# A change to a kernel

A Trainium2 kernel in Tile for eight cores. Each change is traced through the code before it is run; then its result is given, and at the end why.

## The inputs

From the reference program:

~~~python
D_MODEL = 1024
BATCH = 1
SEQ = 1024
DEPTH = 2
GRID_W = 64
CTX_LEN = 256
N_MIXERS = 4
EPS = 1e-6
ROPE_THETA = 10000.0
Q_BLOCK = 128
FNET_GROUPS = 8
FNET_GROUP_DIM = D_MODEL // FNET_GROUPS
DIFF_HEAD_DIM = 64
DIFF_HEADS = D_MODEL // (2 * DIFF_HEAD_DIM)
HGRN_EXPAND = 128
HGRN_HEADS = D_MODEL // HGRN_EXPAND
HGRN_HEAD_V = D_MODEL // HGRN_HEADS
HGRN_FORGET_DIM = HGRN_HEADS * HGRN_EXPAND
HGRN_CHUNK = 64
GQA_HEAD_DIM = 128
GQA_Q_HEADS = D_MODEL // GQA_HEAD_DIM
GQA_KV_HEADS = 2
GQA_GROUP = GQA_Q_HEADS // GQA_KV_HEADS
D_FF = -(-8 * D_MODEL // (3 * 256)) * 256
N_FNET_LAYERS = len(range(0, DEPTH, N_MIXERS))
N_DIFF_LAYERS = len(range(1, DEPTH, N_MIXERS))
N_HGRN_LAYERS = len(range(2, DEPTH, N_MIXERS))
N_GQA_LAYERS = len(range(3, DEPTH, N_MIXERS))
kernel_name = 'hybrid_interleaved_dit_trunk'
_drawn_inputs = setup_float32
def setup_float32(seed: int = 0) -> dict:
    key = jax.random.key(0)
    ks = iter(jax.random.split(key, 32))
    D = D_MODEL
    def nrm(shape, scale):
        return jax.random.normal(next(ks), shape, jnp.float32) * scale
    def gain(shape):
        return 1.0 + nrm(shape, 0.05)
    return {
        'x': nrm((BATCH, SEQ, D), 1.0),
        'c': nrm((BATCH, D), 1.0),
        'ctx': nrm((BATCH, CTX_LEN, D), 1.0),
        'c_ctx': nrm((D,), 1.0),
        'w_ada': nrm((DEPTH, D, 6 * D), 0.5 * D ** -0.5),
        'b_ada': nrm((DEPTH, 6 * D), 0.02),
        'norm_gain': gain((DEPTH, 2, D)),
        'ffn_w_in': nrm((DEPTH, D, 2 * D_FF), D ** -0.5),
        'ffn_w_out': nrm((DEPTH, D_FF, D), D_FF ** -0.5),
        'fnet_w_out': nrm((N_FNET_LAYERS, D, D), D ** -0.5),
        'fnet_b_out': nrm((N_FNET_LAYERS, D), 0.02),
        'diff_w_in': nrm((N_DIFF_LAYERS, D, 3 * D), D ** -0.5),
        'diff_q_gain': gain((N_DIFF_LAYERS, 2, DIFF_HEAD_DIM)),
        'diff_k_gain': gain((N_DIFF_LAYERS, 2, DIFF_HEAD_DIM)),
        'diff_lambda': nrm((N_DIFF_LAYERS, 4, DIFF_HEAD_DIM), 0.1),
        'diff_subln_gain': gain((N_DIFF_LAYERS, 2 * DIFF_HEAD_DIM)),
        'diff_w_out': nrm((N_DIFF_LAYERS, D, D), D ** -0.5),
        'hgrn_w_in': nrm((N_HGRN_LAYERS, D, 5 * D), D ** -0.5),
        'hgrn_lower_bound': nrm((2, DEPTH, HGRN_FORGET_DIM), 1.0),
        'hgrn_norm_gain': gain((N_HGRN_LAYERS, HGRN_HEAD_V)),
        'hgrn_w_out': nrm((N_HGRN_LAYERS, D, D), D ** -0.5),
        'gqa_w_in': nrm((N_GQA_LAYERS, D, (GQA_Q_HEADS + 2 * GQA_KV_HEADS) * GQA_HEAD_DIM), D ** -0.5),
        'gqa_q_gain': gain((N_GQA_LAYERS, GQA_HEAD_DIM)),
        'gqa_k_gain': gain((N_GQA_LAYERS, GQA_HEAD_DIM)),
        'gqa_w_out': nrm((N_GQA_LAYERS, D, D), D ** -0.5),
    }
def setup_float32(seed=0):
    import zlib
    import numpy as np
    out = dict(_drawn_inputs(seed))
    spreads = {}
    factors = {'fnet_b_out': 8.0,
     'diff_q_gain': 8.0,
     'diff_k_gain': 8.0,
     'diff_lambda': 4.231,
     'diff_subln_gain': 5.649}
    for name, (base, spread) in spreads.items():
        noise = np.random.default_rng([zlib.crc32(name.encode()), seed]).standard_normal(out[name].shape)
        drawn = base * np.exp(spread * noise) if base else spread * noise
        out[name] = __import__('jax').numpy.asarray(drawn.astype(out[name].dtype))
    for name, factor in factors.items():
        out[name] = (out[name] * factor).astype(out[name].dtype)
    return out
def setup_inputs():
    return {k: jnp.asarray(v).astype(jnp.bfloat16) for k, v in setup_float32(0).items()}
~~~

## The kernel

This version passes the check below. Parts that the changes do not touch are left out, as marked.

~~~python
import math
from contextlib import ExitStack
import numpy as np
import concourse.bass as bass
from concourse import mybir
BF = mybir.dt.bfloat16
F16 = mybir.dt.float16
F32 = mybir.dt.float32
ACTF = mybir.ActivationFunctionType
ALU = mybir.AluOpType
AX = mybir.AxisListType
GROUPS = [list(range(8))]
D = 1024
FF = 2816
EPS = 1e-6
LAM_INIT = 0.8 - 0.6 * math.exp(-0.3)
# ... lines 17 to 26 stand in the diff
    ae = 2 * np.pi * ((n * 2 * r) % 1024) / 1024
    ao = 2 * np.pi * ((n * (2 * r + 1)) % 1024) / 1024
    ce, se, co, so = np.cos(ae), np.sin(ae), np.cos(ao), np.sin(ao)
# ... lines 30 to 40 left out
def _rope_tables():
# ... lines 42 to 47 left out
    S = sin[:, d % 32].T * np.where(d < 32, -1.0, 1.0)[:, None]
    return np.concatenate([C, S], 1).astype(np.float16)
def kernel(tc, ins, outs):
    nc = tc.nc
    pid = nc.partition_id()
    V, S, PE, GP = nc.vector, nc.scalar, nc.tensor, nc.gpsimd
    dft_d = nc.inline_tensor(_dft_tables(), name="dft_tab")
    c16_d = nc.inline_tensor(_const16(), name="c16_tab")
# ... lines 56 to 80 stand in the diff
                (recv,) = cc.sems
                inc = cc.remote_dma_broadcast_einops(dst, src, remote_sem=recv, rearrange=pat)
                cc.wait_inc(recv, inc, acquire=[dst])
        def ag(dst, src, pat="R p f -> S p R f"):
            with tc.collective(replica_groups=GROUPS, shared_outs=[dst], sems=1) as cc:
# ... lines 86 to 101 stand in the diff
        eps = P.tile([128, 1], F32, name="eps")
        V.memset(eps[:], EPS)
        identb = P.tile([128, 128], BF, name="identb")
        onesb = P.tile([128, 128], BF, name="onesb")
        V.memset(onesb[:], 1.0)
        blkb = P.tile([128, 128], BF, name="blkb")
# ... lines 108 to 114 stand in the diff
        cond = P.tile([128, 8, 2], F16, name="cond")
        HALF = ((0, 96), (96, 160))
        psF = es.enter_context(ExitStack())
        PSB = [psF.enter_context(tc.psum_pool(name="psF", bufs=1)), 5]
        def mm():
            return PSB[0].tile([128, 512], F32, name="mm", tag="mm", bufs=PSB[1])
        def tpt(dt):
            return PSB[0].tile([128, 2048 // mybir.dt.size(dt)], dt, name="tp", tag="tp", bufs=2)
# ... lines 123 to 129 stand in the diff
                for k in range(8):
                    PE.matmul(ps[:, 2 * t:2 * t + 2], wada[t // 3][:, k, (t % 3) * 128:(t % 3 + 1) * 128], cond[:, k, :], start=k == 0, stop=k == 7)
            own = P.tile([128, 6, 2], F32, name=f"modown{i}")
            V.tensor_tensor(own[:], ps[:, 0:12].rearrange("p (t w) -> p t w", w=2),
                            vecs[:, 56 + 6 * i:62 + 6 * i].unsqueeze(2).broadcast_to([128, 6, 2]), op=ALU.add)
            ag(mods[i][:].rearrange("p (r t) w -> p r (t w)", r=8), own[:].rearrange("p t w -> p (t w)"))
        def scale_of(i, j):
            a = P.tile([128, 8, 2], F32, name=f"a{i}{j}")
            sc = mods[i][:, (3 * j + 1) * 8:(3 * j + 2) * 8, :]
            g = vecs[:, 16 + (2 * i + j) * 8:24 + (2 * i + j) * 8].unsqueeze(2).broadcast_to([128, 8, 2])
            V.scalar_tensor_tensor(a[:], sc, 1.0, g, op0=ALU.add, op1=ALU.mult)
            return a
        def shift_of(i, j):
# ... lines 143 to 176 stand in the diff
            if hf == 0:
                V.scalar_tensor_tensor(x[:, 64:96], ps[:, 64:96], gate[:, m, 1:2], x[:, 64:96], op0=ALU.mult, op1=ALU.add)
        hT = P.tile([128, 8, 160], F16, name="hT")
        with tc.tile_pool(name="fnet", bufs=1) as FP:
            xcol = FP.tile([128, 8, 128], BF, name="xcol")
# ... lines 182 to 193 stand in the diff
            S.activation(junk[:], xown[:], ACTF.Square, accum_out=ssx[:])
            ssall = FP.tile([128, 8, 1], F32, name="ssall")
            ag(ssall[:], ssx[:])
# ... lines 197 to 217 stand in the diff
            for t in range(4):
                V.tensor_scalar(xn[:, t, :], xcol[:, 4 + t, :], rst[:, 4 + t:5 + t], None, op0=ALU.mult)
                V.scalar_tensor_tensor(xs[:, t, :], xcol[:, t, :], rst[:, t:t + 1], xn[:, t, :], op0=ALU.mult, op1=ALU.add)
# ... lines 221 to 228 left out
            for t in range(2):
                PE.matmul(pc[:, 0:256], xn[:, 8 + t, :], tab[:, t, 0, ::2], start=t == 0, stop=t == 1)
            xp2 = tpt(BF)
# ... lines 232 to 242 stand in the diff
            for w, n in ((0, 1024), (1, 256)):
                h = n // 2
                c0 = 1.0 / math.sqrt(n * 128.0)
# ... lines 246 to 262 left out
            for w, h in ((0, 512), (1, 128)):
# ... lines 264 to 268 left out
                if w == 0:
                    V.tensor_copy(yA4[:, 0:4, :, 0:64], lo[:].rearrange("p (s a t) -> p s a t", s=4, a=2))
                    S.copy(yA4[:, 4:8, :, 0:64], hi[:][:, ::-1].rearrange("p (s a t) -> p s a t", s=4, a=2))
                else:
                    V.tensor_copy(yA4[:, 0:4, 0, 64:96], lo[:, 0:h].rearrange("p (s t) -> p s t", s=4))
# ... lines 274 to 280 stand in the diff
            V.tensor_tensor(xT[:, :, 0:64], xT[:, :, 0:64], gb[:, :, 0:1].broadcast_to([128, 8, 64]), op=ALU.add)
# ... lines 282 to 323 stand in the diff
        rope = Q.tile([128, 2, 1024], F16, name="rope")
        rows2 = Q.tile([3, 128], BF, name="rows2")
        lamb = Q.tile([128, 4, 64], BF, name="lamb")
        vec2 = P.tile([128, 3], F32, name="vec2")
        nlam = P.tile([128, 1], F32, name="nlam")
        psG = es.enter_context(ExitStack())
        PSB[1] = 4
        PSB[0] = psG.enter_context(tc.psum_pool(name="psG", bufs=1, reuse_waits="tile"))
        accA = [PSB[0].tile([128, n, 96], F32, name=f"accA{n}", tag=f"accA{n}") for n in (5, 3)]
        accB = PSB[0].tile([128, 8, 64], F32, name="accB", tag="accB")
        def acc(m, hf):
            if hf:
                return accB[:, m, :]
            return accA[0][:, m, :] if m < 5 else accA[1][:, m - 5, :]
        def out_mm(ow, j, m, hf):
            a, b = HALF[hf]
            PE.matmul(acc(m, hf), ow[j // 2][:, j % 2, m * 128:(m + 1) * 128], actT[:, j, a:b], start=False, stop=j == 21 and (m == 7 or (m == 4 and hf == 0)))
        zw = P.tile([128, 128], BF, name="zw")
        GP.memset(zw[:], 0.0)
        zx = P.tile([128, 512], BF, name="zx")
# ... lines 344 to 354 stand in the diff
                nc.sync.dma_start(out=rope[:].rearrange("p a b -> p (a b)"), in_=rope_d[:])
                for i, nm in enumerate(("diff_q_gain", "diff_k_gain")):
# ... lines 357 to 407 stand in the diff
        va = P.tile([128, 10, 130], BF, name="va")
        for c in range(2):
            oth = slice(64 - 64 * c, 128 - 64 * c)
            GP.memset(kz[c][oth], 1.0)
        GP.memset(va[:, :, 128:129], 1.0)
# ... lines 413 to 423 stand in the diff
            return ps, ins_
        def ep1(ps, g, n):
            t16 = Q.tile([128, 512], F16, name="t16", tag="t16", bufs=3)
            sq = Q.tile([128, 512], BF, name="sqq", tag="sqq", bufs=3)
            S.activation(t16[:, 0:n], ps[:, 0:n], ACTF.Copy, scale=g)
            S.activation(sq[:, 0:n], ps[:, 0:n], ACTF.Square)
# ... lines 430 to 442 stand in the diff
                rot = Q.tile([128, 512], F16, name="rot", tag="rot", bufs=2)
                V.tensor_tensor(r1[:], t16[:], rope[:, 0, r0:r0 + 512], op=ALU.mult)
                V.tensor_tensor(r2[:], prt[:], rope[:, 1, r0:r0 + 512], op=ALU.mult)
                V.tensor_tensor(rot[:], r1[:], r2[:], op=ALU.add)
            for c in range(2):
                own = slice(64 * c, 64 * c + 64)
                V.tensor_tensor(dst[c][own, d0:d0 + n], rot[own, 0:n], rr[own, 0:n], op=ALU.mult)
        def v1(ps, n):
            vt = Q.tile([128, 512], BF, name="vt", tag="vt", bufs=2)
# ... lines 452 to 458 stand in the diff
        def lat(hf):
            return lambda k: hall[hf][:, :, k, 0:64]
        kc_, _ = proj(1, lambda k: hall[0][:, :, k, 64:96], 256)
# ... lines 462 to 468 left out
        pva, _ = proj(2, lat(0), 512)
        vta = v1(pva, 512)
        ep2(e_qa, qz, 0, 0)
# ... lines 472 to 478 stand in the diff
        e_qb = ep1(qb, gq, 512)
        ep2(e_kb, kz, 768, 512)
        pvb, _ = proj(2, lat(1), 512)
        vtb = v1(pvb, 512)
# ... lines 483 to 523 stand in the diff
                PE.matmul(mp[:, i * 128:(i + 1) * 128], mz[i][:], ident, start=True, stop=True)
            S.copy(qz[0][64:128, b * 256:(b + 1) * 256], mp[64:128, :])
            S.copy(qz[1][0:64, b * 256:(b + 1) * 256], mp[0:64, :])
        pTs = {}
        def p2_units(b):
            us = []
            pTs[b] = [A_.tile([128, 10, 256], BF, name=f"pT{c}", tag=f"pT{c}", bufs=2) for c in range(2)]
            for c in range(2):
                for t in range(0, 10, 2):
                    def f(c=c, t=t):
                        st = PB.tile([128, 2, 256], F32, name="st", tag="st", bufs=2)
                        for i in range(2):
                            PE.matmul(st[:, i, :], kz[c][:, (t + i) * 128:(t + i + 1) * 128], qz[c][:, b * 256:(b + 1) * 256], start=True, stop=True)
                        S.activation(pTs[b][c][:, t:t + 2, :], st[:], ACTF.Exp)
                    us.append(f)
            return us
        def av_units(b):
            us = []
            for i in range(2):
# ... lines 543 to 550 left out
                def f1(i=i, qt=qt, box=box):
# ... lines 552 to 564 left out
                    rs = A_.tile([128, 1], F32, name="ors", tag="ors", bufs=2)
# ... lines 566 to 573 left out
        def emit_late():
            while late:
                qt, o16 = late.pop(0)
                tp = PB.tile([128, 128], F16, name="otp", tag="o", bufs=2)
# ... lines 578 to 640 stand in the diff
            for q in range(4):
                m = h * 4 + q
                PE.transpose(tp[:, q * 128:(q + 1) * 128], x1T[:, m, :], id32[:])
                dg = FN.tile([128, 128], F16, name="dg", tag="dg", bufs=2)
                V.tensor_scalar(dg[:], ident, g12[:, m, 0:1], None, op0=ALU.mult)
# ... lines 646 to 655 stand in the diff
            cs = slice(c * 256, (c + 1) * 256)
            ps = mm()
# ... lines 658 to 664 left out
~~~

## The check

Each version is built for the chip and then run in the instruction-level simulator with its race detector on. The run must end, and the outputs must be finite and agree with the reference within bounds. A version can fail by a data race, a semaphore race, a deadlock, NaN or inf, wrong values, a read of memory that it has not written, or a refusal by the build. The simulator fills memory that was never written with NaN and refuses most reads of bytes that still belong to an earlier tile. Tile gives a tile its slot at its first write; tiles of one tag take their slots in the order in which the code first writes them, while other ready work may be reordered; a deadlock over slots is found when the kernel is built.

## Change 1, to the kernel above

~~~diff
--- before.py
+++ after.py
@@ -17,10 +17,7 @@
 CORES = ("core_a", "core_b", "hbm")
 TD = mybir.DependencyInfo(mybir.DependencyClass.Sync, mybir.DependencyReason.DATA)
 def input_shard_spec():
-    return {
-        "w_ada": (None, None, CORES),
-        "b_ada": (None, CORES),
-    }
+    return {}
 def _dft_tables():
     n = np.arange(512)[:, None]
     r = np.arange(256)[None]
@@ -56,25 +53,27 @@
     rope_d = nc.inline_tensor(_rope_tables(), name="rope_tab")
     es = ExitStack()
     with es:
+        es.enter_context(tc.manual_schedule())
         P = es.enter_context(tc.tile_pool(name="persist", bufs=1))
         ring = es.enter_context(tc.tile_pool(name="ring", bufs=8))
         oring = es.enter_context(tc.tile_pool(name="oring", bufs=11))
         big = []
-        def wdma(out, in_, gate=None, lag=3):
+        hold = [None]
+        def wdma(out, in_, lag=3):
             d = nc.sync.dma_start(out=out, in_=in_)
             if len(big) >= lag:
                 tc.add_manual_dep(d.ins, big[-lag].ins.name, TD, reason="queue depth")
-            if gate is not None:
-                tc.add_manual_dep(d.ins, gate.ins.name, TD, reason="exchange first")
+            if hold[0] is not None:
+                tc.add_manual_dep(d.ins, hold[0].ins.name, TD, reason="exchange first")
             big.append(d)
             return d
         def rtile(shape, dt=BF):
             return ring.tile(shape, dt, name="rw", tag="rw")
-        def load_cols(src, c0, n, gate=None):
+        def load_cols(src, c0, n):
             w = rtile([128, 8, n])
             s = src.rearrange("(k p) f -> p k f", p=128)
             for h in range(2):
-                wdma(w[:, 4 * h:4 * h + 4, :], s[:, 4 * h:4 * h + 4, c0:c0 + n], gate if h == 0 else None)
+                wdma(w[:, 4 * h:4 * h + 4, :], s[:, 4 * h:4 * h + 4, c0 if isinstance(c0, slice) else slice(c0, c0 + n)] if not callable(c0) else s[:, 4 * h:4 * h + 4, c0()])
             return w
         def a2a(dst, src, pat):
             with tc.collective(replica_groups=GROUPS, shared_outs=[dst], sems=1) as cc:
@@ -86,16 +85,17 @@
                 (recv,) = cc.sems
                 inc = cc.remote_dma_broadcast_einops(dst, src, remote_sem=recv, repeat=pat)
                 cc.wait_inc(recv, inc, acquire=[dst])
-        xown = P.tile([128, D], BF, name="xown")
+        WK = es.enter_context(tc.tile_pool(name="work", bufs=1))
+        XO = es.enter_context(ExitStack())
+        xown = XO.enter_context(tc.tile_pool(name="xo", bufs=1)).tile([128, D], BF, name="xown")
         nc.sync.dma_start(out=xown[:], in_=ins["x"][0][bass.ds(pid * 128, 128), :])
-        rows = P.tile([68, 128], BF, name="rows")
+        rows = P.tile([71, 128], BF, name="rows")
         def row(r0, n, src):
             nc.sync.dma_start(out=rows[r0:r0 + n, :], in_=src)
         row(0, 8, ins["c"].rearrange("a (k p) -> (a k) p", p=128))
         row(8, 8, ins["c_ctx"].rearrange("(k p) -> k p", p=128))
-        row(56, 12, ins["b_ada"].rearrange("i (t p) -> (i t) p", p=128))
-        row(16, 32, ins["norm_gain"].rearrange("i j (k p) -> (i j k) p", p=128))
-        row(48, 8, ins["fnet_b_out"].rearrange("a (k p) -> (a k) p", p=128))
+        row(68, 2, ins["b_ada"][0].rearrange("(t p) -> t p", p=128)[bass.ds(pid, 9), :][::8, :])
+        row(70, 1, ins["norm_gain"][0, 0].rearrange("(t p) -> t p", p=128)[bass.ds(pid, 1), :])
         c16 = P.tile([128, 7, 128], F16, name="c16")
         nc.sync.dma_start(out=c16[:].rearrange("p a b -> p (a b)"), in_=c16_d[:])
         Cc, Sc, nSc, ident, perm, blk, ones = (c16[:, i, :] for i in range(7))
@@ -108,7 +108,7 @@
         dmy = P.tile([128, 1], F32, name="dmy")
         def preload(func):
             S.activation(dmy[:], eps[:], func)
-        vecs = P.tile([128, 68], F32, name="vecs")
+        vecs = P.tile([128, 71], F32, name="vecs")
         mods = [P.tile([128, 48, 2], F32, name=f"mods{i}") for i in range(2)]
         xT = P.tile([128, 8, 192], F32, name="xT")
         xT4 = xT[:].rearrange("p m (a t) -> p m a t", a=2)
@@ -123,7 +123,7 @@
         def sst():
             return PSB[0].tile([128, 512], F32, name="ssp", tag="ssp", bufs=1)
         def load_ada(i):
-            return [load_cols(ins["w_ada"][i], h * 384, 384) for h in range(2)]
+            return [load_cols(ins["w_ada"][i], lambda h=h: bass.ds(pid * 768 + h * 384, 384), 384) for h in range(2)]
         def ada(i, wada):
             ps = mm()
             for t in range(6):
@@ -143,34 +143,35 @@
             return mods[i][:, 3 * j * 8:(3 * j + 1) * 8, :]
         def gate_of(i, j):
             return mods[i][:, (3 * j + 2) * 8:(3 * j + 3) * 8, :]
-        WK = es.enter_context(tc.tile_pool(name="work", bufs=1))
         class Stat:
             def __init__(self, n):
                 self.n, self.ps, self.pend = n, sst(), []
-            def push(self, m, xap):
-                sq = WK.tile([128, 128], BF, name="sq", tag="sq", bufs=10)
-                S.activation(sq[:, 0:self.n], xap, ACTF.Square)
-                self.pend.append((m, sq))
+            def push(self, m, xap, nm=1):
+                sq = WK.tile([128, 512], BF, name="sq", tag="sq", bufs=4)
+                S.activation(sq[:, 0:nm * self.n].rearrange("p (m t) -> p m t", m=nm), xap, ACTF.Square)
+                self.pend += [(m + i, sq[:, i * self.n:(i + 1) * self.n]) for i in range(nm)]
             def flush(self, keep=0):
                 while len(self.pend) > keep:
                     m, sq = self.pend.pop(0)
-                    PE.matmul(self.ps[:, 0:self.n], onesb[:], sq[:, 0:self.n], start=m == 0, stop=m == 7)
+                    PE.matmul(self.ps[:, 0:self.n], onesb[:], sq, start=m == 0, stop=m == 7)
             def rstd(self):
                 self.flush()
                 rs = WK.tile([128, 128], F32, name="nrs", tag="nrs", bufs=2)
                 S.activation(rs[:, 0:self.n], self.ps[:, 0:self.n], ACTF.Abs_reciprocal_sqrt, bias=eps[:], scale=1.0 / D)
                 return rs
-        def modulate(dst, xsrc, rs, n, a, sh):
-            for m in range(8):
-                xr = WK.tile([128, 128], F32, name="xr", tag="xr", bufs=4)
-                V.tensor_tensor(xr[:, 0:n], xsrc[:, m, 0:n], rs[:, 0:n], op=ALU.mult)
-                lat = min(n, 64)
-                if m % 2 == 0:
-                    V.tensor_scalar(dst[:, m, 0:lat], xr[:, 0:lat], a[:, m, 0:1], sh[:, m, 0:1], op0=ALU.mult, op1=ALU.add)
-                else:
-                    S.activation(dst[:, m, 0:lat], xr[:, 0:lat], ACTF.Identity, bias=sh[:, m, 0:1], scale=a[:, m, 0:1])
+        def premod(xsrc, n, a):
+            xa = WK.tile([128, 8, 96], F32, name="xa", tag="xa", bufs=2)
+            V.tensor_tensor(xa[:, :, 0:64], xsrc[:, :, 0:64], a[:, :, 0:1].broadcast_to([128, 8, 64]), op=ALU.mult)
+            if n > 64:
+                V.tensor_tensor(xa[:, :, 64:n], xsrc[:, :, 64:n], a[:, :, 1:2].broadcast_to([128, 8, n - 64]), op=ALU.mult)
+            return xa
+        def modulate(dst, xa, rs, n, sh):
+            for h in range(2):
+                ms = slice(4 * h, 4 * h + 4)
+                V.tensor_tensor(xa[:, ms, 0:n], xa[:, ms, 0:n], rs[:, 0:n].unsqueeze(1).broadcast_to([128, 4, n]), op=ALU.mult)
+                V.tensor_tensor(dst[:, ms, 0:64], xa[:, ms, 0:64], sh[:, ms, 0:1].broadcast_to([128, 4, 64]), op=ALU.add)
                 if n > 64:
-                    GP.tensor_scalar(dst[:, m, 64:n], xr[:, 64:n], a[:, m, 1:2], sh[:, m, 1:2], op0=ALU.mult, op1=ALU.add)
+                    V.tensor_tensor(dst[:, ms, 64:n], xa[:, ms, 64:n], sh[:, ms, 1:2].broadcast_to([128, 4, n - 64]), op=ALU.add)
         def residual(m, hf, ps, gate):
             x = xT4[:, m, hf, :]
             V.scalar_tensor_tensor(x[:, 0:64], ps[:, 0:64], gate[:, m, 0:1], x[:, 0:64], op0=ALU.mult, op1=ALU.add)
@@ -182,12 +183,21 @@
             wdma(xcol[:], ins["x"][0].rearrange("(t p) c -> p t c", p=128)[:, :, bass.ds(pid * 128, 128)])
             ctxf = FP.tile([128, 2, D], BF, name="ctxf")
             wdma(ctxf[:], ins["ctx"][0].rearrange("(t p) c -> p t c", p=128))
-            wada0 = load_ada(0)
+            wown = FP.tile([128, 8, 2, 128], BF, name="wown")
+            wsrc = ins["w_ada"][0].rearrange("(k p) f -> p k f", p=128)
+            for j in range(2):
+                wdma(wown[:, :, j, :], wsrc[:, :, bass.ds(j * D + pid * 128, 128)])
             tab = FP.tile([128, 4, 2, 512], F16, name="tab")
             for q in range(2):
                 wdma(tab[:, 2 * q:2 * q + 2].rearrange("p a b c -> p (a b c)"), dft_d[:, q * 2048:(q + 1) * 2048])
             ctxown = FP.tile([32, D], BF, name="ctxown")
             wdma(ctxown[:], ins["ctx"][0][bass.ds(pid * 32, 32), :])
+            rowsb = FP.tile([64, 128], BF, name="rowsb")
+            for i in range(2):
+                nc.sync.dma_start(out=rowsb[40 + 6 * i:46 + 6 * i, :], in_=ins["b_ada"][i].rearrange("(t p) -> t p", p=128)[bass.ds(pid * 6, 6), :])
+            nc.sync.dma_start(out=rowsb[0:32, :], in_=ins["norm_gain"].rearrange("i j (k p) -> (i j k) p", p=128))
+            nc.sync.dma_start(out=rowsb[32:40, :], in_=ins["fnet_b_out"].rearrange("a (k p) -> (a k) p", p=128))
+            wada0 = load_ada(0)
             wf = [load_cols(ins["fnet_w_out"][0], h * 512, 512) for h in range(2)]
             junk = FP.tile([128, D], BF, name="junk")
             ssx = FP.tile([128, 1], F32, name="ssx")
@@ -197,21 +207,31 @@
             V.tensor_copy(identb[:], ident)
             V.tensor_copy(blkb[:], blk)
             vp = tpt(BF)
-            PE.transpose(vp[:, 0:68], rows[:], identb[0:68, 0:68])
-            V.tensor_copy(vecs[:], vp[:, 0:68])
+            PE.transpose(vp[:, 0:71], rows[:], identb[0:71, 0:71])
+            V.tensor_copy(vecs[:, 0:16], vp[:, 0:16])
+            V.tensor_copy(vecs[:, 68:71], vp[:, 68:71])
             S.activation(cond[:].rearrange("p k w -> p w k"), vecs[:, 0:16].rearrange("p (w k) -> p w k", w=2), ACTF.Silu)
+            preload(ACTF.Abs_reciprocal_sqrt)
             ssc = FP.tile([128, 2], F32, name="ssc")
             for t in range(2):
                 S.activation(junk[:], ctxf[:, t, :], ACTF.Square, accum_out=ssc[:, t:t + 1])
             rst = FP.tile([128, 10], F32, name="rst")
             S.activation(rst[:, 8:10], ssc[:], ACTF.Abs_reciprocal_sqrt, bias=eps[:], scale=1.0 / D)
             S.activation(rst[:, 0:8], ssall[:, :, 0], ACTF.Abs_reciprocal_sqrt, bias=eps[:], scale=1.0 / D)
-            ada(0, wada0)
             xp = tpt(BF)
             for m in range(8):
                 PE.transpose(xp[:, m * 128:(m + 1) * 128], xown[:, m * 128:(m + 1) * 128], identb[:])
             S.copy(xT4[:, :, :, 0:64].rearrange("p m a t -> p a m t")[:, 0], xp[:].rearrange("p (m a t) -> p a m t", m=8, a=2)[:, 0])
             S.copy(xT4[:, :, :, 0:64].rearrange("p m a t -> p a m t")[:, 1], xp[:].rearrange("p (m a t) -> p a m t", m=8, a=2)[:, 1])
+            pown = sst()
+            for j in range(2):
+                for k in range(8):
+                    PE.matmul(pown[:, 2 * j:2 * j + 2], wown[:, k, j, :], cond[:, k, :], start=k == 0, stop=k == 7)
+            osh = FP.tile([128, 2], F32, name="osh")
+            osc = FP.tile([128, 2], F32, name="osc")
+            V.tensor_scalar(osh[:], pown[:, 0:2], vecs[:, 68:69], None, op0=ALU.add)
+            V.tensor_scalar(osc[:], pown[:, 2:4], vecs[:, 69:70], 1.0, op0=ALU.add, op1=ALU.add)
+            V.tensor_scalar(osc[:], osc[:], vecs[:, 70:71], None, op0=ALU.mult)
             xn = FP.tile([128, 10, 128], F16, name="xn")
             xs = FP.tile([128, 4, 128], F16, name="xs")
             xd = FP.tile([128, 4, 128], F16, name="xd")
@@ -232,11 +252,6 @@
             for m in range(8):
                 PE.transpose(xp2[:, m * 32:(m + 1) * 32], ctxown[:, m * 128:(m + 1) * 128], identb[0:32, 0:32])
             S.copy(xT4[:, :, 0, 64:96], xp2[:, 0:256].rearrange("p (m t) -> p m t", m=8))
-            a01 = scale_of(0, 0)
-            osc = FP.tile([128, 2], F32, name="osc")
-            osh = FP.tile([128, 2], F32, name="osh")
-            V.tensor_copy(osc[:], a01[:, bass.ds(pid, 1), :].rearrange("p a w -> p (a w)"))
-            V.tensor_copy(osh[:], mods[0][:, bass.ds(pid, 1), :].rearrange("p a w -> p (a w)"))
             u = FP.tile([128, 2, 514], F16, name="u")
             v = FP.tile([128, 2, 514], F16, name="v")
             V.memset(v[:], 0.0)
@@ -274,7 +289,10 @@
                     S.copy(yA4[:, 4:8, 0, 64:96], hi[:, 0:h][:, ::-1].rearrange("p (s t) -> p s t", s=4))
             yT = FP.tile([128, 8, 160], F16, name="yT")
             a2a(yT[:], yA[:, :, 0:160], "R p S f -> S p R f")
-            preload(ACTF.Abs_reciprocal_sqrt)
+            vpb = tpt(BF)
+            PE.transpose(vpb[:, 0:52], rowsb[0:52, :], identb[0:52, 0:52])
+            V.tensor_copy(vecs[:, 16:68], vpb[:, 0:52])
+            ada(0, wada0)
             gb = FP.tile([128, 8, 2], F32, name="gb")
             g01 = gate_of(0, 0)
             V.tensor_tensor(gb[:], g01, vecs[:, 48:56].unsqueeze(2).broadcast_to([128, 8, 2]), op=ALU.mult)
@@ -282,42 +300,49 @@
             V.tensor_tensor(xT[:, :, 64:96], xT[:, :, 64:96], gb[:, :, 1:2].broadcast_to([128, 8, 32]), op=ALU.add)
             V.tensor_tensor(xT[:, :, 96:160], xT[:, :, 96:160], gb[:, :, 0:1].broadcast_to([128, 8, 64]), op=ALU.add)
             a02, sh02 = scale_of(0, 1), shift_of(0, 1)
-            first = None
-            for hf, (a, b) in enumerate(HALF):
-                st = Stat(b - a)
-                for m in range(8):
+            def wf_half(hf, ms, st):
+                a, b = HALF[hf]
+                for m in ms:
                     ps = mm()
                     for k in range(8):
-                        i_ = PE.matmul(ps[:, 0:b - a], wf[m // 4][:, k, (m % 4) * 128:(m % 4 + 1) * 128], yT[:, k, a:b], start=k == 0, stop=k == 7)
-                        first = first or i_
+                        PE.matmul(ps[:, 0:b - a], wf[m // 4][:, k, (m % 4) * 128:(m % 4 + 1) * 128], yT[:, k, a:b], start=k == 0, stop=k == 7)
                     residual(m, hf, ps, g01)
-                    st.push(m, xT[:, m, a:b])
+                    st.push(m, xT[:, m:m + 1, a:b])
                     st.flush(3)
-                rs = st.rstd()
-                modulate(hT[:, :, a:b], xT[:, :, a:b], rs, b - a, a02, sh02)
+            sa = Stat(96)
+            wf_half(0, range(8), sa)
+            xa = premod(xT[:, :, 0:96], 96, a02)
+            rs = sa.rstd()
+            modulate(hT[:, :, 0:96], xa, rs, 96, sh02)
+            sb = Stat(64)
+            wf_half(1, range(8), sb)
+            xa = premod(xT[:, :, 96:160], 64, a02)
+            rs = sb.rstd()
+            modulate(hT[:, :, 96:160], xa, rs, 64, sh02)
             preload(ACTF.Silu)
+        XO.close()
         psF.close()
         actT = P.tile([128, 22, 160], BF, name="actT")
-        def load_in(i, c, gate=None):
+        def load_in(i, c):
             w = rtile([128, 8, 2, 256])
             wi = ins["ffn_w_in"][i].rearrange("(k p) f -> p k f", p=128)
             for a in range(2):
-                wdma(w[:, :, a, :], wi[:, :, a * FF + c * 256:a * FF + (c + 1) * 256], gate if a == 0 else None)
+                wdma(w[:, :, a, :], wi[:, :, a * FF + c * 256:a * FF + (c + 1) * 256])
             return w
-        def load_out(i, c, gate=None):
+        def load_out(i, c):
             w = oring.tile([128, 2, 1024], BF, name="ow", tag="ow")
-            wdma(w[:], ins["ffn_w_out"][i].rearrange("(j p) d -> p j d", p=128)[:, 2 * c:2 * c + 2, :], gate)
+            wdma(w[:], ins["ffn_w_out"][i].rearrange("(j p) d -> p j d", p=128)[:, 2 * c:2 * c + 2, :])
             return w
-        def up(c, w, h, parts, n):
+        def up(c, w, h, a, b):
+            n = b - a
             pg, pu_ = mm(), mm()
-            for a, b in parts:
-                for ps, g in ((pg, 0), (pu_, 1)):
-                    for j in range(2):
-                        for k in range(8):
-                            PE.matmul(ps[:, j * n + a:j * n + b], w[:, k, g, j * 128:(j + 1) * 128], h[:, k, a:b], start=k == 0, stop=k == 7)
+            for ps, g in ((pg, 0), (pu_, 1)):
+                for j in range(2):
+                    for k in range(8):
+                        PE.matmul(ps[:, j * n:(j + 1) * n], w[:, k, g, j * 128:(j + 1) * 128], h[:, k, a:b], start=k == 0, stop=k == 7)
             sl = WK.tile([128, 320], F32, name="sl", tag="sl", bufs=2)
             S.activation(sl[:, 0:2 * n], pg[:, 0:2 * n], ACTF.Silu)
-            V.tensor_tensor(actT[:, 2 * c:2 * c + 2, 0:n], sl[:, 0:2 * n].rearrange("p (j t) -> p j t", j=2),
+            V.tensor_tensor(actT[:, 2 * c:2 * c + 2, a:b], sl[:, 0:2 * n].rearrange("p (j t) -> p j t", j=2),
                             pu_[:, 0:2 * n].rearrange("p (j t) -> p j t", j=2), op=ALU.mult)
         QP = es.enter_context(ExitStack())
         Q = QP.enter_context(tc.tile_pool(name="qkv", bufs=1, reuse_waits="tile"))
@@ -344,11 +369,14 @@
         GP.memset(zx[:], 0.0)
         for a_, n in ((accA[0], 480), (accA[1], 288), (accB, 512)):
             PE.matmul(a_[:].rearrange("p a t -> p (a t)"), zw[:], zx[:, 0:n], start=True, stop=False)
-        ow = []
-        TAIL = 16
-        wq = None
+        def out_all(j):
+            for m in range(8):
+                for hf in range(2):
+                    out_mm(ow, j, m, hf)
+        SPLIT = 7
+        win0, ow = [], []
         for c in range(11):
-            w = load_in(0, c, first if c == 0 else None)
+            win0.append(load_in(0, c))
             ow.append(load_out(0, c))
             if c == 4:
                 wada1 = load_ada(1)
@@ -357,51 +385,74 @@
                     nc.sync.dma_start(out=rows2[i:i + 1, :], in_=ins[nm].rearrange("a c d -> a (c d)"))
                 nc.sync.dma_start(out=rows2[2:3, :], in_=ins["diff_subln_gain"][:, :])
                 nc.sync.dma_start(out=lamb[:], in_=ins["diff_lambda"].rearrange("a j d -> a (j d)").broadcast_to([128, 256]).rearrange("p (j d) -> p j d", j=4))
-            up(c, w, hT, HALF if c < 2 else ((0, 160),), 160)
-            if c > 0:
-                for j in (2 * c - 2, 2 * c - 1):
-                    if j < TAIL:
-                        for m in range(8):
-                            for hf in range(2):
-                                out_mm(ow, j, m, hf)
             if c == 7:
-                ada(1, wada1)
+                wqkv = rtile([128, 8, 3, 128])
+                wsrc = ins["diff_w_in"][0].rearrange("(k p) (s f) -> p k s f", p=128, s=3)
+                for i in (1, 0, 2):
+                    wdma(wqkv[:, :, i, :], wsrc[:, :, i, bass.ds(pid * 128, 128)])
+        for hf in range(2):
+            for c in range(2):
+                up(c, win0[c], hT, *HALF[hf])
+        for c in range(2, SPLIT):
+            up(c, win0[c], hT, 0, 160)
+            for j in (2 * c - 4, 2 * c - 3):
+                out_all(j)
+            if c == 5:
                 lt = Q.tile([128, 2, 64], F32, name="lt")
                 ls = Q.tile([128, 4], F32, name="ls")
                 V.tensor_tensor(lt[:], lamb[:, 0:4:2, :], lamb[:, 1:4:2, :], op=ALU.mult)
                 V.tensor_reduce(ls[:, 0:2], lt[:], axis=AX.X, op=ALU.add)
                 rp2 = mm()
-                rpb = Q.tile([128, 4], F32, name="rpb")
                 PE.matmul(rp2[:, 0:3], rows2[:], identb[0:3, 0:3], start=True, stop=True)
                 V.tensor_copy(vec2[:], rp2[:, 0:3])
                 V.tensor_scalar(vec2[:, 0:1], vec2[:, 0:1], 0.125, None, op0=ALU.mult)
                 V.tensor_scalar(vec2[:, 2:3], vec2[:, 2:3], 1.0 - LAM_INIT, None, op0=ALU.mult)
+                ada(1, wada1)
         gq, gk, gsub = (vec2[:, i:i + 1] for i in range(3))
-        wqkv = rtile([128, 8, 3, 128])
-        wsrc = ins["diff_w_in"][0].rearrange("(k p) (s f) -> p k s f", p=128, s=3)
-        for i in (1, 0, 2):
-            wdma(wqkv[:, :, i, :], wsrc[:, :, i, bass.ds(pid * 128, 128)])
-        S.activation(ls[:, 2:4], ls[:, 0:2], ACTF.Exp)
-        V.tensor_tensor(nlam[:], ls[:, 3:4], ls[:, 2:3], op=ALU.subtract)
-        V.tensor_scalar(nlam[:], nlam[:], -LAM_INIT, None, op0=ALU.add)
-        preload(ACTF.Abs_reciprocal_sqrt)
         g02 = gate_of(0, 1)
         a11, sh11 = scale_of(1, 0), shift_of(1, 0)
         hh = [Q.tile([128, 8, 96], F16, name="hA"), Q.tile([128, 8, 64], F16, name="hB")]
         hall = [Q.tile([128, 8, 8, 96], F16, name="hallA"), Q.tile([128, 8, 8, 64], F16, name="hallB")]
-        for hf, (a, b) in enumerate(HALF):
+        def out_half(hf):
+            a, b = HALF[hf]
             st = Stat(b - a)
-            for grp in ((range(5), range(5, 8)) if hf == 0 else (range(8),)):
-                for m in grp:
-                    for j in range(TAIL, 22):
+            for g0, g1 in (((0, 5), (5, 8)) if hf == 0 else ((0, 8),)):
+                for m in range(g0, g1):
+                    for j in range(2 * SPLIT - 2, 22):
                         out_mm(ow, j, m, hf)
-                for m in grp:
-                    residual(m, hf, acc(m, hf), g02)
-                    st.push(m, xT[:, m, a:b])
-                st.flush(5)
-            rs = st.rstd()
-            modulate(hh[hf], xT[:, :, a:b], rs, b - a, a11, sh11)
-            ag(hall[hf][:].rearrange("p r k t -> p r (k t)"), hh[hf][:].rearrange("p k t -> p (k t)"))
+                n = g1 - g0
+                src = accB[:] if hf else accA[0 if g0 == 0 else 1][:]
+                tmp = WK.tile([128, 8, 96], F32, name="xa", tag="xa", bufs=2)
+                V.tensor_tensor(tmp[:, 0:n, 0:64], src[:, :, 0:64], g02[:, g0:g1, 0:1].broadcast_to([128, n, 64]), op=ALU.mult)
+                if hf == 0:
+                    V.tensor_tensor(tmp[:, 0:n, 64:96], src[:, :, 64:96], g02[:, g0:g1, 1:2].broadcast_to([128, n, 32]), op=ALU.mult)
+                V.tensor_tensor(xT[:, g0:g1, a:b], xT[:, g0:g1, a:b], tmp[:, 0:n, 0:b - a], op=ALU.add)
+                st.push(g0, xT[:, g0:g1, a:b], n)
+            return st
+        for c in range(SPLIT, 11):
+            up(c, win0[c], hT, *HALF[0])
+            if c == SPLIT:
+                for j in (2 * c - 4, 2 * c - 3):
+                    out_all(j)
+        preload(ACTF.Abs_reciprocal_sqrt)
+        st = out_half(0)
+        xa = premod(xT[:, :, 0:96], 96, a11)
+        up(SPLIT, win0[SPLIT], hT, *HALF[1])
+        rs = st.rstd()
+        modulate(hh[0], xa, rs, 96, sh11)
+        preload(ACTF.Silu)
+        for c in range(SPLIT + 1, 11):
+            up(c, win0[c], hT, *HALF[1])
+        preload(ACTF.Abs_reciprocal_sqrt)
+        st = out_half(1)
+        xa = premod(xT[:, :, 96:160], 64, a11)
+        rs = st.rstd()
+        modulate(hh[1], xa, rs, 64, sh11)
+        with tc.collective(replica_groups=GROUPS, shared_outs=[hall[0][:], hall[1][:]], sems=2) as cc:
+            incs = [cc.remote_dma_broadcast_einops(hall[hf][:].rearrange("p r k t -> p r (k t)"), hh[hf][:].rearrange("p k t -> p (k t)"),
+                                                   remote_sem=cc.sems[hf], repeat="R p f -> S p R f") for hf in range(2)]
+            for hf in range(2):
+                cc.wait_inc(cc.sems[hf], incs[hf], acquire=[hall[hf][:]])
         psG.close()
         kz = [P.tile([128, 1280], F16, name=f"kz{c}") for c in range(2)]
         qz = [P.tile([128, 1024], F16, name=f"qz{c}") for c in range(2)]
@@ -413,11 +464,30 @@
         x1T = P.tile([128, 8, 128], F32, name="x1T")
         GP.tensor_copy(x1T[:, :, 0:64], xT[:, :, 0:64])
         GP.tensor_copy(x1T[:, :, 64:128], xT[:, :, 96:160])
-        psQ = es.enter_context(ExitStack())
-        PSB[1] = 3
-        PSB[0] = psQ.enter_context(tc.psum_pool(name="psQ", bufs=1, reuse_waits="tile"))
+        AT = es.enter_context(ExitStack())
+        PB = AT.enter_context(tc.psum_pool(name="psB", bufs=1, reuse_waits="tile"))
+        def mmq():
+            return PB.tile([128, 512], F32, name="mmq", tag="st", bufs=2)
+        mz = [P.tile([128, 128], F16, name=f"mz{i}") for i in range(2)]
+        for m_ in mz:
+            GP.memset(m_[:], 0.0)
+        KC = ((0, 512), (512, 768), (768, 1280))
+        mxs = {}
+        def p1(qt, ch):
+            k0, k1 = KC[ch]
+            if ch == 0:
+                mxs[qt] = P.tile([128, 2, 3], F32, name="mx", tag="mx", bufs=4)
+            sp = PB.tile([128, 2, 512], F32, name="sp", tag="sp", bufs=2)
+            for c in range(2):
+                r = slice(64 * c, 64 * c + 64)
+                PE.matmul(sp[:, c, 0:k1 - k0], qz[c][r, qt * 128:(qt + 1) * 128], kz[c][r, k0:k1], start=True, stop=True)
+            V.tensor_reduce(mxs[qt][:, :, ch], sp[:, :, 0:k1 - k0], axis=AX.X, op=ALU.max)
+            if ch == 2:
+                mr = P.tile([128, 2], F32, name="mr", tag="mr", bufs=2)
+                V.tensor_reduce(mr[:], mxs[qt][:], axis=AX.X, op=ALU.max)
+                V.tensor_scalar(mz[qt % 2][:, 64::-64], mr[:], -1.0, None, op0=ALU.mult)
         def proj(i, mov, n):
-            ps = mm()
+            ps = mmq()
             out = ps[:, 0:n].rearrange("p (r t) -> p r t", r=8)
             for k in range(8):
                 ins_ = PE.matmul(out, wqkv[:, k, i, :], mov(k), start=k == 0, stop=k == 7)
@@ -430,13 +500,13 @@
             return t16, sq, n
         def ep2(t, dst, d0, r0):
             t16, sq, n = t
-            pss = PSB[0].tile([128, 512], F32, name="pss", tag="pss", bufs=2)
+            pss = PB.tile([128, 512], F32, name="pss", tag="o", bufs=2)
             PE.matmul(pss[:, 0:n], blkb[:], sq[:, 0:n], start=True, stop=True)
             rr = Q.tile([128, 512], F16, name="rr", tag="rr", bufs=2)
             S.activation(rr[:, 0:n], pss[:, 0:n], ACTF.Abs_reciprocal_sqrt, bias=eps[:], scale=1.0 / 64)
             rot = t16
             if r0 is not None:
-                prt = PSB[0].tile([128, 512], F32, name="prt", tag="pss", bufs=2)
+                prt = PB.tile([128, 512], F32, name="prt", tag="o", bufs=2)
                 PE.matmul(prt[:, 0:n], perm, t16[:, 0:n], start=True, stop=True)
                 r1 = Q.tile([128, 512], F16, name="r1", tag="r1", bufs=2)
                 r2 = Q.tile([128, 512], F16, name="r2", tag="r2", bufs=2)
@@ -452,7 +522,7 @@
             S.copy(vt[:, 0:n], ps[:, 0:n])
             return vt
         def v2(vt, n, t0):
-            tp = PSB[0].tile([128, 512], BF, name="vtp", tag="pss", bufs=2)
+            tp = PB.tile([128, 512], BF, name="vtp", tag="o", bufs=2)
             for i in range(n // 128):
                 PE.transpose(tp[:, i * 128:(i + 1) * 128], vt[:, i * 128:(i + 1) * 128], identb[:])
             V.tensor_copy(va[:, t0:t0 + n // 128, 0:128], tp[:, 0:n].rearrange("p (a b) -> p a b", b=128))
@@ -472,7 +542,10 @@
         pvc, _ = proj(2, lambda k: hall[0][:, :, k, 64:96], 256)
         vtc = v1(pvc, 256)
         v2(vta, 512, 0)
-        kb, gate_b = proj(1, lat(1), 512)
+        for qt in range(2):
+            for ch in range(2):
+                p1(qt, ch)
+        kb, hold[0] = proj(1, lat(1), 512)
         e_kb = ep1(kb, gk, 512)
         v2(vtc, 256, 4)
         qb, _ = proj(0, lat(1), 512)
@@ -483,41 +556,20 @@
         ep2(e_qb, qz, 512, 512)
         v2(vtb, 512, 6)
         preload(ACTF.Exp)
-        psQ.close()
-        QP.close()
-        wo = [load_cols(ins["diff_w_out"][0], h * 512, 512, gate_b if h == 0 else None) for h in range(2)]
-        win1 = [load_in(1, c) for c in range(5)]
-        wout1 = [load_out(1, c) for c in range(4)]
+        S.activation(ls[:, 2:4], ls[:, 0:2], ACTF.Exp)
+        V.tensor_tensor(nlam[:], ls[:, 3:4], ls[:, 2:3], op=ALU.subtract)
+        V.tensor_scalar(nlam[:], nlam[:], -LAM_INIT, None, op0=ALU.add)
+        wo = [load_cols(ins["diff_w_out"][0], h * 512, 512) for h in range(2)]
+        win1 = [load_in(1, c) for c in range(6)]
+        wout1 = [load_out(1, c) for c in range(3)]
         oA = [P.tile([128, 8, 64], F16, name=f"oA{i}") for i in range(2)]
         oT = [P.tile([128, 8, 64], F16, name=f"oT{i}") for i in range(2)]
         mhalf = P.tile([128, 1], F32, name="mhalf")
         V.memset(mhalf[:], -0.5)
-        AT = es.enter_context(ExitStack())
+        for qt in range(2):
+            p1(qt, 2)
+        QP.close()
         A_ = AT.enter_context(tc.tile_pool(name="att", bufs=1, reuse_waits="tile"))
-        PB = AT.enter_context(tc.psum_pool(name="psB", bufs=1, reuse_waits="tile"))
-        mz = [A_.tile([128, 128], F16, name=f"mz{i}") for i in range(2)]
-        for m_ in mz:
-            V.memset(m_[:], 0.0)
-        KC = ((0, 512), (512, 768), (768, 1280))
-        mxs = {}
-        def p1_units(b):
-            us = []
-            for qt in (2 * b, 2 * b + 1):
-                for ch, (k0, k1) in enumerate(KC):
-                    def f(qt=qt, ch=ch, k0=k0, k1=k1):
-                        if ch == 0:
-                            mxs[qt] = A_.tile([128, 2, 3], F32, name="mx", tag="mx", bufs=4)
-                        sp = PB.tile([128, 2, 512], F32, name="sp", tag="sp", bufs=2)
-                        for c in range(2):
-                            r = slice(64 * c, 64 * c + 64)
-                            PE.matmul(sp[:, c, 0:k1 - k0], qz[c][r, qt * 128:(qt + 1) * 128], kz[c][r, k0:k1], start=True, stop=True)
-                        V.tensor_reduce(mxs[qt][:, :, ch], sp[:, :, 0:k1 - k0], axis=AX.X, op=ALU.max)
-                        if ch == 2:
-                            mr = A_.tile([128, 2], F32, name="mr", tag="mr", bufs=2)
-                            V.tensor_reduce(mr[:], mxs[qt][:], axis=AX.X, op=ALU.max)
-                            V.tensor_scalar(mz[qt % 2][:, 64::-64], mr[:], -1.0, None, op0=ALU.mult)
-                    us.append(f)
-            return us
         def mrow(b):
             mp = PB.tile([128, 256], F32, name="mp", tag="o", bufs=2)
             for i in range(2):
@@ -578,63 +630,75 @@
                 PE.transpose(tp[:], o16[:], ident)
                 r = (qt % 4) * 2
                 S.activation(oA[qt // 4][:, r:r + 2, :].rearrange("p a t -> p (a t)"), tp[:], ACTF.Copy, scale=gsub)
-        for f in p1_units(0):
-            f()
         mrow(0)
         for b in range(4):
             a2 = p2_units(b)
-            a1 = p1_units(b + 1) if b < 3 else []
-            av = av_units(b - 1) if b > 0 else []
-            for i in range(10):
-                a2[i]()
-                if i % 2 == 1 and i // 2 < len(a1):
-                    a1[i // 2]()
-                if i == 9 and a1:
-                    a1[5]()
-                if i in (1, 3, 5, 7) and av:
-                    av[i // 2]()
-                    if i == 7:
-                        emit_late()
-            if b == 2:
-                pass
+            a1 = [(lambda qt=qt, ch=ch: p1(qt, ch)) for qt in (2 * b + 2, 2 * b + 3) for ch in range(3)] if b < 3 else [None] * 6
+            av = av_units(b - 1) if b > 0 else [None] * 4
+            order = [a2[0], a1[0], a1[1], a2[1], av[0], a2[2], a2[3], a1[2], a1[3], av[1], a2[4], a2[5], a2[6], a1[4], a1[5], av[2],
+                     a2[7], a2[8], av[3], a2[9]]
+            for f in order:
+                if f is not None:
+                    f()
             if b < 3:
                 mrow(b + 1)
+            emit_late()
             if b == 2:
                 a2a(oT[0][:], oA[0][:], "R p S f -> S p R f")
         for f in av_units(3):
             f()
+        g11 = gate_of(1, 0)
+        a12, sh12 = scale_of(1, 1), shift_of(1, 1)
+        h1 = hT[:, :, 0:128]
+        stl = [None, None]
+        def wo_half(hf, ms, tile_):
+            a, b = 64 * hf, 64 * hf + 64
+            for m in ms:
+                ps = tile_()
+                for k in range(8):
+                    g = PE.matmul(ps[:, 0:64], wo[m // 4][:, k, (m % 4) * 128:(m % 4 + 1) * 128], oT[hf][:, k, :], start=k == 0, stop=k == 7)
+                V.scalar_tensor_tensor(x1T[:, m, a:b], ps[:, 0:64], g11[:, m, 0:1], x1T[:, m, a:b], op0=ALU.mult, op1=ALU.add)
+                if m % 4 == 3:
+                    stl[hf].push(m - 3, x1T[:, m - 3:m + 1, a:b], 4)
+            return g
+        def sst():
+            return PB.tile([128, 512], F32, name="ssq", tag="sp", bufs=2)
+        stl[0] = Stat.__new__(Stat)
+        stl[0].n, stl[0].ps, stl[0].pend = 64, PB.tile([128, 512], F32, name="ssq", tag="ssq", bufs=1) if False else None, []
+        wo_half(0, range(8), mmq)
         emit_late()
         a2a(oT[1][:], oA[1][:], "R p S f -> S p R f")
-        preload(ACTF.Abs_reciprocal_sqrt)
         AT.close()
-        PSB[1] = 5
+        PSB[1] = 6
         PSB[0] = es.enter_context(tc.psum_pool(name="psC", bufs=1, reuse_waits="tile"))
         FN = es.enter_context(tc.tile_pool(name="fin", bufs=1, reuse_waits="tile"))
-        g11 = gate_of(1, 0)
-        a12, sh12 = scale_of(1, 1), shift_of(1, 1)
-        h1 = P.tile([128, 8, 128], F16, name="h1")
-        for hf in range(2):
-            a, b = 64 * hf, 64 * hf + 64
-            st = Stat(64)
-            for m in range(8):
-                ps = mm()
-                for k in range(8):
-                    gate_o = PE.matmul(ps[:, 0:64], wo[m // 4][:, k, (m % 4) * 128:(m % 4 + 1) * 128], oT[hf][:, k, :], start=k == 0, stop=k == 7)
-                V.scalar_tensor_tensor(x1T[:, m, a:b], ps[:, 0:64], g11[:, m, 0:1], x1T[:, m, a:b], op0=ALU.mult, op1=ALU.add)
-                st.push(m, x1T[:, m, a:b])
-                st.flush(3)
-            rs = st.rstd()
-            modulate(h1[:, :, a:b], x1T[:, :, a:b], rs, 64, a12, sh12)
-        preload(ACTF.Silu)
-        for c in range(5, 11):
-            win1.append(load_in(1, c, gate_o if c == 5 else None))
-        for c in range(4, 11):
-            wout1.append(load_out(1, c))
         id32 = P.tile([128, 128], F32, name="id32")
-        V.tensor_copy(id32[:], ident)
         x2n = FN.tile([128, D], F32, name="x2n")
         G2 = FN.tile([128, D], F32, name="G2")
         g12 = gate_of(1, 1)
+        stl[0].ps = PSB[0].tile([128, 512], F32, name="ssp", tag="ssp", bufs=1)
+        preload(ACTF.Abs_reciprocal_sqrt)
+        xa = premod(x1T[:, :, 0:64], 64, a12)
+        rs = stl[0].rstd()
+        modulate(h1[:, :, 0:64], xa, rs, 64, sh12)
+        preload(ACTF.Silu)
+        for c in range(3):
+            up(c, win1[c], h1, 0, 64)
+        stl[1] = Stat.__new__(Stat)
+        stl[1].n, stl[1].ps, stl[1].pend = 64, PSB[0].tile([128, 512], F32, name="ssp", tag="ssp", bufs=1), []
+        preload(ACTF.Abs_reciprocal_sqrt)
+        hold[0] = wo_half(1, range(8), mm)
+        xa = premod(x1T[:, :, 64:128], 64, a12)
+        rs = stl[1].rstd()
+        modulate(h1[:, :, 64:128], xa, rs, 64, sh12)
+        preload(ACTF.Silu)
+        for c in range(6, 11):
+            win1.append(load_in(1, c))
+        for c in range(3, 11):
+            wout1.append(load_out(1, c))
+        for c in range(3, 5):
+            up(c, win1[c], h1, 0, 64)
+        V.tensor_copy(id32[:], ident)
         def natural(h):
             tp = mm()
             gp = mm()
@@ -646,10 +710,12 @@
                 PE.matmul(gp[:, q * 128:(q + 1) * 128], ones, dg[:], start=True, stop=True)
             S.copy(x2n[:, h * 512:(h + 1) * 512], tp[:])
             S.copy(G2[:, h * 512:(h + 1) * 512], gp[:])
-        for c in range(11):
-            up(c, win1[c], h1, ((0, 64), (64, 128)) if c < 2 else ((0, 128),), 128)
-            if c in (5, 7):
-                natural((c - 5) // 2)
+        for c in range(5):
+            up(c, win1[c], h1, 64, 128)
+        for c in range(5, 11):
+            up(c, win1[c], h1, 0, 128)
+            if c in (6, 8):
+                natural((c - 6) // 2)
         fin = FN.tile([128, D], BF, name="fin")
         fall = FN.tile([128, 4, 8, 256], BF, name="fall")
         for c in range(4):
~~~

### Trace

1. Hunks in order.
 - `input_shard_spec` now returns `{}`.
 - `tc.manual_schedule()` is entered. `wdma` loses `gate` and gains the shared `hold[0]`. `load_cols` accepts a callable.
 - Pool `work` moves up, and pool `xo` is added. `rows` grows from `[68,128]` to `[71,128]` with a new set of `row(...)` loads, and `vecs` grows to 71 columns.
 - `load_ada` slices by `pid`. `Stat` gets `sq` as [128,512] with bufs 4. `modulate` is split by the new `premod` (tag `xa`, bufs 2).
 - `wown`, `rowsb` and `pown` are added, and `osh` and `osc` are now computed from `pown`. The `vp` transpose is widened to 71 columns and a second transpose `vpb` comes later. `ada(0)` moves behind the all-to-all.
 - FFN 0 is split by halves (`SPLIT = 7`), and all its loads are issued first.
 - The two gathers merge into one collective with two semaphores.
 - `psQ` disappears, and `psB` opens early with `mmq` on tag `st`. `p1` and `mz` move into the projections.
 - The attention order, `wo_half` and FFN 1 are rearranged.

2. Shards. `w_ada` and `b_ada` are now whole, so `bass.ds(pid * 768 + h * 384, 384)` has its last start at 7*768+384 = 5760, ending at 6144 = 6*D. The `b_ada` rows in `rowsb`, `bass.ds(pid * 6, 6)`, end at 48. `[bass.ds(pid, 9), :][::8, :]` picks rows pid and pid+8, the shift and scale tiles of column block pid. The bounds hold.

3. `rows`: who writes each partition? Before, `row` covered 0-7, 8-15, 16-47, 48-55 and 56-67, all 68. After the change the calls are `row(0, 8, ...)`, `row(8, 8, ...)`, `row(68, 2, ...)` and `row(70, 1, ...)`. The `row(56, 12`, `row(16, 32` and `row(48, 8` lines are removed. Their data now goes to another tile, `rowsb`. Partitions 16 to 67 of `rows`, 52 of the 71, have no writer among these calls.

4. Does some other line fill them before the read? From the allocation to the transpose the printed text and the hunks are contiguous (c16, `eps`, `identb`, `onesb`, `blkb`, `dmy`, `vecs`, `mods`, `xT`, the helper functions, the `fnet` loads, `ssx`, the gather, the identity copies). The memsets there are on `eps` and `onesb`; none names `rows`. The address comes from `persist`, bufs 1, early in the kernel, with no previous owner whose data could stand there.

5. The read: `PE.transpose(vp[:, 0:71], rows[:], identb[0:71, 0:71])`. The operand is the whole tile, all 71 partitions, so the instruction reads 52 partitions x 256 bytes that nothing wrote. The two copies, `vecs[:, 0:16]` and `vecs[:, 68:71]`, skip columns 16-67 of the result. Does that close it? They narrow only the read of `vp`; the PE operand remains whole. The Trainium skill's TensorE page describes a transpose as `out = in.T @ identity` on the matmul array, so as arithmetic each output sums over all 71 partitions, and NaN times zero is NaN: even columns 0-15, hence `cond`, would be spoiled. If the simulator moves data unchanged instead, the read of unwritten bytes still takes place. This is found on every core and every schedule.

6. `rowsb`, for contrast: rows 0-31, 32-39, 40-45 and 46-51 are written, and the transpose takes `rowsb[0:52, :]`. Every partition read is written; `vecs[:, 16:68]` lines up with the old offsets 16, 48 and 56.

7. `pown` on tag `ssp`: two groups share one bank, run one after the other. The second `start` clears bits, not data, so columns 0:2 stay. VectorE reads afterwards, and `sa` takes the slot once those reads are done.

8. `Stat`: in `wf_half` the fourth push leaves four pending, `flush(3)` retires m=0, and the fifth push takes that slot. Four slots suffice. `out_half(0)` pushes widths 5*96=480 and 3*96=288, and `out_half(1)` pushes 8*64=512, all within 512.

9. FFN 0 accumulation: `out_all` gives j=0..9 for c=2..6, then j=10,11 at c=7, and `out_half` takes 12..21. All 22 appear once per half. `stop` falls on m=4 and m=7 for half 0 and m=7 for half 1, each last in its bank.

10. PSUM: psF is 5+2+1 = 8 banks; psG is 4+3+1 = 8; psB is st 2, sp 2x2, o 2 = 8; psC is mm 6 + ssp 1 = 7, with no `tp` use printed there. All fit.

11. Ring slots, 8: wada0 0-1, wf 2-3, win0[0..4] 4-8, wada1 9-10, win0[5] 11, win0[6] 12 in the slot of win0[0]. That DMA sits on the sync queue before `up(0)` in the text. Can PE starve? `up(0)` needs only tile 4, loaded earlier, and `hT`; win0[7] waits on win0[1], wqkv on win0[2], win0[10] on `up(5)` in c=5. Each release comes from PE work whose own weights are already ahead on the queue, so there is no cycle. How `manual_schedule` treats a slot whose readers are written later is not printed, so nothing is rested on it.

12. Attention: `p1` for b+1 writes `mz` after `mrow(b)` in the order. At b=2 `emit_late()` stands before the first `a2a`, after `av_units(1)` finishes qt 2 and 3. `stl[0].ps` is None during `wo_half(0)`, but `push` does not touch it, and it is set before `rstd`.

13. Weighing. The certain fault is step 5, met near the start of the kernel: the transpose reads `rows` partitions 16-67 that no line writes. NaN downstream is its consequence, the read itself coming first. The slot order in step 11 is only an open point. The forecast is failure by a read of never-written memory, with NaN as the alternative name for the same fault.

Verdict before the run: it reads memory that it has not written, or goes out of bounds (chance of passing: 12 in 100).

### Result

The version passed the check.

## Why change 1 passed

A near version was refused by the build:

~~~text
ValueError: Not enough space for pool "qkv" with 43.78125 kb per partition, max_allocated=0 in MemoryType.SB. There was 40.6875 kb per partition left
Pool allocated at kernel.py:419
~~~

From that version to this one:

~~~diff
--- before.py
+++ after.py
@@ -86,5 +86,7 @@
                 inc = cc.remote_dma_broadcast_einops(dst, src, remote_sem=recv, repeat=pat)
                 cc.wait_inc(recv, inc, acquire=[dst])
-        xown = P.tile([128, D], BF, name="xown")
+        WK = es.enter_context(tc.tile_pool(name="work", bufs=1))
+        XO = es.enter_context(ExitStack())
+        xown = XO.enter_context(tc.tile_pool(name="xo", bufs=1)).tile([128, D], BF, name="xown")
         nc.sync.dma_start(out=xown[:], in_=ins["x"][0][bass.ds(pid * 128, 128), :])
         rows = P.tile([71, 128], BF, name="rows")
@@ -142,5 +144,4 @@
         def gate_of(i, j):
             return mods[i][:, (3 * j + 2) * 8:(3 * j + 3) * 8, :]
-        WK = es.enter_context(tc.tile_pool(name="work", bufs=1))
         class Stat:
             def __init__(self, n):
@@ -320,4 +321,5 @@
             modulate(hT[:, :, 96:160], xa, rs, 64, sh02)
             preload(ACTF.Silu)
+        XO.close()
         psF.close()
         actT = P.tile([128, 22, 160], BF, name="actT")
@@ -648,5 +650,5 @@
         g11 = gate_of(1, 0)
         a12, sh12 = scale_of(1, 1), shift_of(1, 1)
-        h1 = P.tile([128, 8, 128], F16, name="h1")
+        h1 = hT[:, :, 0:128]
         stl = [None, None]
         def wo_half(hf, ms, tile_):
@@ -657,5 +659,6 @@
                     g = PE.matmul(ps[:, 0:64], wo[m // 4][:, k, (m % 4) * 128:(m % 4 + 1) * 128], oT[hf][:, k, :], start=k == 0, stop=k == 7)
                 V.scalar_tensor_tensor(x1T[:, m, a:b], ps[:, 0:64], g11[:, m, 0:1], x1T[:, m, a:b], op0=ALU.mult, op1=ALU.add)
-                stl[hf].push(m, x1T[:, m:m + 1, a:b])
+                if m % 4 == 3:
+                    stl[hf].push(m - 3, x1T[:, m - 3:m + 1, a:b], 4)
             return g
         def sst():
~~~

The riskiest place is SBUF space when `QP` opens. The near version was refused there: pool "qkv" needs 43.78125 kb per partition and 40.6875 kb were left, 3.09375 kb short. The message states the rule: a pool must fit in what the open pools leave.

Two edits free the space. `xown`, `[128, D]` in BF, is 2048 bytes per partition. It moves from the persistent pool to "xo", which `XO.close()` gives back before `QP` opens. `h1 = hT[:, :, 0:128]` removes a persistent F16 tile of 8 x 128 x 2 = 2048 bytes. Together they free 4 kb, so 44.6875 kb are available, 0.90625 kb more than needed. Neither alone would do, assuming the rest of the layout is unchanged.

Opening "work" before "xo" leaves only SBUF pools closed earlier above "xo". `xown` is last read inside the fnet block by the `xp` transposes, before `XO.close()`. The last reads of `hT` by layer 0 are `up(c, win0[c], hT, *HALF[1])`, written before `modulate(h1[:, :, 0:64], ...)`; Tile tracks the write after read on that one tile.

The unwritten rows of `rows` do no harm: the run passed with finite outputs, so their NaN did not reach columns 0 to 15 and 68 to 70 of `vp`, and no copy takes columns 16 to 67.

The trace in hindsight. Steps 5 and 13 went wrong; steps 3 and 4 hold. Partitions 16 to 67 of `rows` are indeed unwritten and `PE.transpose(vp[:, 0:71], rows[:], identb[0:71, 0:71])` reads them. Step 5 assumed that this read is itself a failure, or that the sum spreads NaN. The check lists a read of unwritten memory among the failures, but the run shows that this read, by `PE.transpose`, was not refused.

The Trainium skill's PSUM page says that a transpose writes the input dtype uncast, which fits moved data better than a sum. Then `vecs[:, 0:16]` and `vecs[:, 68:71]` pick only written rows, and the later `vpb` copy fills 16 to 67. What the chip does with NaN bit patterns in those unused rows was not run.

No step visited the SBUF total or the reuse of `hT` as `h1`. The counts in steps 2, 9 and 10 hold.

To carry over. When a PE transpose takes in rows that no line wrote, follow the matching output columns to their readers before calling a failure. When a kernel adds persistent tiles, add up what is still open where the next large pool opens.
